# A change to a kernel

A Trainium2 kernel in raw Bass. Each change is traced through the code before it is run; then its result is given, and at the end why.

## The inputs

From the reference program:

~~~python
D_MODEL = 1024
BATCH = 1
SEQ = 256
DEPTH = 2
GRID_W = 64
CTX_LEN = 256
HEAD_DIM = D_MODEL // 16
N_ATT_HEADS = 6
N_ATT_KV = 2
N_NA_HEADS = 4
N_RET_HEADS = 6
ATT_Q = N_ATT_HEADS * HEAD_DIM
ATT_KV = N_ATT_KV * HEAD_DIM
NA_W = N_NA_HEADS * HEAD_DIM
RET_W = N_RET_HEADS * HEAD_DIM
MIX_W = ATT_Q + NA_W + RET_W
IN_COLS = ATT_Q + 2 * ATT_KV + 3 * NA_W + 4 * RET_W
Q_BLOCK = 128
NA_WIN_ROWS = 8
NA_WIN_COLS = 16
RET_CHUNK = 128
ROPE_THETA = 10000.0
N_EXPERTS = 16
N_EXPERT_GROUPS = 4
TOP_GROUPS = 1
TOP_K = 2
D_EXPERT = 512
EPS = 1e-6
NEG_INF = -1e30
kernel_name = 'hybrid_diffusion_trunk'
_drawn_inputs = setup_inputs
def setup_inputs(seed: int = 0) -> dict:
    key = jax.random.key(seed)
    ks = jax.random.split(key, 21)
    nrm = jax.random.normal
    f = jnp.float32
    sd = D_MODEL ** -0.5
    decay_init = jnp.log(2.0 ** (5.0 + jnp.arange(N_RET_HEADS, dtype=f)) - 1.0)
    return {
        'x': nrm(ks[0], (BATCH, SEQ, D_MODEL), f),
        'c': nrm(ks[1], (BATCH, D_MODEL), f),
        'ctx': nrm(ks[2], (BATCH, CTX_LEN, D_MODEL), f),
        'c_ctx': nrm(ks[3], (D_MODEL,), f),
        'w_ada': nrm(ks[4], (DEPTH, D_MODEL, 6 * D_MODEL), f) * (0.5 * sd),
        'b_ada': 0.02 * nrm(ks[5], (DEPTH, 6 * D_MODEL), f),
        'norm1_g': 1.0 + 0.02 * nrm(ks[6], (DEPTH, D_MODEL), f),
        'norm2_g': 1.0 + 0.02 * nrm(ks[7], (DEPTH, D_MODEL), f),
        'w_in': nrm(ks[8], (DEPTH, D_MODEL, IN_COLS), f) * sd,
        'q_norm_g': 1.0 + 0.02 * nrm(ks[9], (DEPTH, HEAD_DIM), f),
        'k_norm_g': 1.0 + 0.02 * nrm(ks[10], (DEPTH, HEAD_DIM), f),
        'na_rpb': 0.1 * nrm(ks[11], (DEPTH, N_NA_HEADS, 2 * NA_WIN_ROWS - 1, 2 * NA_WIN_COLS - 1), f),
        'ret_decay': decay_init[None, None, :] + 0.05 * nrm(ks[12], (DEPTH, 2, N_RET_HEADS), f),
        'mix_g': 1.0 + 0.02 * nrm(ks[13], (DEPTH, MIX_W), f),
        'w_out': nrm(ks[14], (DEPTH, MIX_W, D_MODEL), f) * MIX_W ** -0.5,
        'w_router': nrm(ks[15], (D_MODEL, N_EXPERTS), f) * sd,
        'b_router': 0.01 * nrm(ks[16], (N_EXPERTS,), f),
        'w_exp1': nrm(ks[17], (DEPTH, N_EXPERTS, D_MODEL, D_EXPERT), f) * sd,
        'w_exp3': nrm(ks[18], (DEPTH, N_EXPERTS, D_MODEL, D_EXPERT), f) * sd,
        'w_exp2': nrm(ks[19], (DEPTH, N_EXPERTS, D_EXPERT, D_MODEL), f) * D_EXPERT ** -0.5,
        'final_g': 1.0 + 0.02 * nrm(ks[20], (D_MODEL,), f),
    }
def setup_inputs(seed=0):
    import zlib
    import numpy as np
    out = dict(_drawn_inputs(seed))
    spreads = {}
    factors = {'q_norm_g': 8.0, 'k_norm_g': 8.0, 'na_rpb': 2.988, 'mix_g': 2.745, 'final_g': 2.939}
    for name, (base, spread) in spreads.items():
        noise = np.random.default_rng([zlib.crc32(name.encode()), seed]).standard_normal(out[name].shape)
        drawn = base * np.exp(spread * noise) if base else spread * noise
        out[name] = __import__('jax').numpy.asarray(drawn.astype(out[name].dtype))
    for name, factor in factors.items():
        out[name] = (out[name] * factor).astype(out[name].dtype)
    return out
~~~

## The kernel

This version passes the check below. Parts that the changes do not touch are left out, as marked.

~~~python
from contextlib import ExitStack
import numpy as np
import concourse.bass as bass
from concourse import mybir
F32 = mybir.dt.float32
F32R = mybir.dt.float32r
I32 = mybir.dt.int32
U32 = mybir.dt.uint32
ALU = mybir.AluOpType
ACT = mybir.ActivationFunctionType
X_AXIS = mybir.AxisListType.X
P = 128
D = 1024
DEPTH = 2
KD = D // P
SEQ = 256
CTX = 256
NT = (SEQ + CTX) // P
LT = SEQ // P
HD = 64
GRID_W = 64
IN_COLS = 2944
# ... lines 23 to 27 left out
HALF = 512
# ... lines 29 to 31 left out
N_Q, N_K, N_V = 640, 896, 1152
R_Q, R_K, R_V, R_G = 1408, 1792, 2176, 2560
# ... lines 34 to 39 stand in the diff
ADA_RET = range(6, 12)
ADA_MERGE = [range(12, 14), range(21, 22)]
ADA_ROUTE = [range(14, 16), range(22, 23)]
ADA_SLOTS = [range(16, 20), range(23, 24)]
ADA_COMBINE = range(20, 21)
_ada_first = [0] * (DEPTH * N_ADA)
WIN0, WOUT0, MOE0 = [0] * DEPTH, [0] * DEPTH, [0] * DEPTH
STREAM = [("ada", ADA_START), ("ada", ADA_NORM), ("win", 0), ("ada", ADA_RET), ("ada", ADA_MERGE[0]), ("wout", 0),
          ("ada", ADA_ROUTE[0]), ("ada", ADA_SLOTS[0]), ("moe", 0), ("ada", ADA_COMBINE), ("win", 1),
          ("ada", ADA_MERGE[1]), ("wout", 1), ("ada", ADA_ROUTE[1]), ("ada", ADA_SLOTS[1]), ("moe", 1)]
_b = 0
for _kind, _what in STREAM:
    if _kind == "ada":
        for _job in _what:
            _ada_first[_job] = _b
# ... lines 55 to 66 stand in the diff
    width = win_cols(n)
    if t < q_tiles(l):
        return [(0, width)]
    out = []
    for a, b in ((A_K, N_Q), (N_K, R_Q), (R_K, R_G)):
# ... lines 72 to 81 stand in the diff
    for _what, _count in (("norm1", NT), ("merge", q_tiles(_l)), ("norm2", q_tiles(_l))):
        ROWS_BEFORE[_l, _what] = _n
        _n += _count
PAIRS = {
    "A": [(A_Q + 128 * i, True) for i in range(3)] + [(A_K, False)],
# ... lines 87 to 104 left out
UNITS = [units(l) for l in range(DEPTH)]
UNITS_BEFORE = [0, len(UNITS[0])]
# ... lines 107 to 113 left out
SCORE_BANK = [0, 1, 6]
# ... lines 115 to 155 left out
def trunk(nc, g, out):
    mod_d = nc.dram_tensor("mod_scratch", [DEPTH, 2, 6 * D], F32).ap()
    rpb_d = nc.dram_tensor("rpb_scratch", [DEPTH * 4 * 15, 128], F32).ap()
    near_d = nc.dram_tensor("bias_scratch", [DEPTH * 4 * 15, GRID_W, GRID_W], F32).ap()
    h2_d = [nc.dram_tensor(f"h2_scratch{l}", [q_tiles(l) * P, D], F32).ap() for l in range(DEPTH)]
    slot_d = [nc.dram_tensor(f"slot_token_scratch{l}", [P * SLOT_T[l], 1], U32).ap() for l in range(DEPTH)]
    y_d = [nc.dram_tensor(f"y_scratch{l}", [P * SLOT_T[l], D], F32).ap() for l in range(DEPTH)]
    with ExitStack() as ctx:
        def sb(name, shape, dt=F32):
            return ctx.enter_context(nc.sbuf_tensor("sb_" + name, shape, dt))
        def sem(name):
            return ctx.enter_context(nc.semaphore(name))
# ... lines 168 to 183 stand in the diff
        c_col = sb("c_col", [P, KD, 2])
        w_rt = sb("w_router", [P, KD, N_EXP])
        b_rt = sb("b_router", [P, N_EXP])
        qk_gain = sb("qk_gain", [P, DEPTH, 2, HD])
        lg = sb("log_decay", [P, 4, 2 * DEPTH * N_RH])
        lgt = sb("log_decay_tmp", [P, 2, 2 * DEPTH * N_RH])
        cols = sb("norm_cols", [P, 5, KD])
# ... lines 191 to 201 left out
        rowbuf = R2
# ... lines 203 to 210 left out
        ps = ctx.enter_context(nc.psum_tensor("ps", [P, 8, HALF], F32))
        w_full = [sem(f"w_full{i}") for i in range(RING)]
        w_used = sem("w_used")
        in_c, in_x, in_tables, in_const, in_decay = sem("in_c"), sem("in_x"), sem("in_tables"), sem("in_const"), sem("in_decay")
        in_rpb, rpb_out, bias_spread = sem("in_rpb"), sem("rpb_out"), sem("bias_spread")
        in_brow = [sem(f"in_brow{i}") for i in range(2)]
        mod_out = [sem(f"mod_out{i}") for i in range(2)]
        in_brow_first, mod_out_first = sem("in_brow_first"), sem("mod_out_first")
        in_cols, cols_ready = sem("in_cols"), sem("cols_ready")
        in_rows, in_mix, in_gate, in_bias = sem("in_rows"), sem("in_mix"), sem("in_gate"), sem("in_bias")
# ... lines 221 to 225 left out
        ov_w_in = [sem(f"ov_w_in{l}") for l in range(DEPTH)]
        ov_xg_in = [sem(f"ov_xg_in{l}") for l in range(DEPTH)]
        ov_y_out = [sem(f"ov_y_out{l}") for l in range(DEPTH)]
        fin_in, res_out = sem("fin_in"), sem("res_out")
        dve_step, act_step = sem("dve_step"), sem("act_step")
        pad_zero, eps_set = sem("pad_zero"), sem("eps_set")
        silu_c, decay_u, decay_ready = sem("silu_c"), sem("decay_u"), sem("decay_ready")
# ... lines 233 to 238 stand in the diff
        pair_mm, pair_act, pair_dve = sem("pair_mm"), sem("pair_act"), sem("pair_dve")
        score_mm, max_ready, probs_ready = sem("score_mm"), sem("max_ready"), sem("probs_ready")
# ... lines 241 to 251 left out
        ov_pe = [sem(f"ov_pe{l}") for l in range(DEPTH)]
        ov_act = [sem(f"ov_act{l}") for l in range(DEPTH)]
# ... lines 254 to 260 stand in the diff
            return R3[0:2, 1, (job % 2) * HALF:(job % 2 + 1) * HALF]
        def row_uses(job):
            return (job - N_FIRST) // 2 + 1
# ... lines 264 to 267 left out
        xg = [Z[:, 1024 * i:1024 * (i + 1)] for i in range(2)]
        xgT = [Z[:, 2048 + 1024 * i:3072 + 1024 * i].rearrange("p (k t) -> p k t", k=KD) for i in range(2)]
        s1 = Z[:, 4096:4608]
        act_sb = Z[:, 4608:5120]
# ... lines 272 to 277 stand in the diff
            eng.wait_ge(slots_ready, l + 1)
            n_ov = eng.value_load(ovinfo[0:1, 0:1], min_val=0, max_val=OV_MAX[0])
# ... lines 280 to 289 left out
        def _(sp):
            def load(b, dst, src):
                if b >= RING:
                    sp.wait_ge(w_used, b - RING + 1)
                sp.dma_start(dst, src).then_inc(full(b)[0], 16)
# ... lines 295 to 305 left out
            sp.dma_start(c_raw[:, 0, :], g["c"].rearrange("o (p k) -> p (o k)", k=KD)).then_inc(in_c, 16)
            sp.dma_start(c_raw[:, 1, :], g["c_ctx"].rearrange("(p k) -> p k", k=KD)).then_inc(in_c, 16)
            ada(ADA_START)
            ada(ADA_NORM)
            for l in range(DEPTH):
                for n in range(N_WIN):
                    if l == 0 and n == 0:
# ... lines 313 to 319 stand in the diff
                    ada(ADA_RET)
                ada(ADA_MERGE[l])
                for n in range(N_WOUT):
                    b = WOUT0[l] + n
                    load(b, slot(b).rearrange("p (k c) -> p k c", k=KD),
                         g["w_out"][l].rearrange("(p k) c -> p k c", k=KD)[:, :, n * HALF:(n + 1) * HALF])
# ... lines 326 to 329 left out
                def turn(e, b0, off):
                    for m, src in enumerate((w13(g["w_exp1"], l, e), w2(l, e - 1), w13(g["w_exp3"], l, e))):
                        b = b0 + m
                        sp.wait_ge(w_used, off + b - RING + 1)
                        sp.dma_start(slot(b), src).then_inc(full(b)[0], 16)
# ... lines 335 to 342 left out
                def ov_tile(t, n_ov):
                    eid = sp.value_load(ovinfo[0:1, 1 + t:2 + t], min_val=0, max_val=N_EXP - 1)
                    for m, src in enumerate((w13(g["w_exp1"], l, eid), w13(g["w_exp3"], l, eid), w2(l, eid))):
                        sp.dma_start(ring[:, m, :], src).then_inc(ov_w_in[l], 16)
                    sp.wait_ge(ov_pe[l], 4 * t + 4)
                    sp.nop()
                overflow(sp, l, ov_tile, lambda: sp.wait_ge(w_used, MOE0[l] + N_MOE))
# ... lines 350 to 352 left out
        def _(pe):
            mm, tp = nc.tensor.matmul, nc.tensor.transpose
            def ada(jobs, bank0=0):
                for job in jobs:
# ... lines 357 to 359 left out
                    pe.wait_ge(*full(b))
# ... lines 361 to 363 left out
                    last.then_inc(w_used, 1)
            def rows_transposed(n):
                pe.wait_ge(row_ready, n + 1)
                if n >= 2:
                    pe.wait_ge(rowT_act, n - 1)
                    pe.wait_ge(rowT_dve, n - 1)
                src = rowbuf[:, n % 2, :].rearrange("p (c k) -> p k c", k=KD)
                for half in range(2):
                    for q in range(4):
                        last = tp(ps[:, 2 + 2 * (n % 2) + half, q * P:(q + 1) * P], src[:, 4 * half + q, :], ident)
                    last.then_inc(rowT_mm, 1)
            def projection(l):
                first = ROWS_BEFORE[l, "norm1"]
# ... lines 377 to 402 stand in the diff
                    if job >= 4:
# ... lines 404 to 411 left out
            def attention(l):
                us, before = UNITS[l], UNITS_BEFORE[l]
                def scores(i):
# ... lines 415 to 417 left out
                    bank = ps[:, SCORE_BANK[n % 3], :]
# ... lines 419 to 531 left out
            def moe(l):
# ... lines 533 to 560 left out
                def y(e, i):
# ... lines 562 to 566 left out
                    for k in range(KF):
                        for half in range(2):
# ... lines 569 to 571 left out
                            w_hi, w_lo = w2_hi[:, k % 2, cols], w2_lo[:, k % 2, cols]
# ... lines 573 to 632 left out
            for l in range(DEPTH):
# ... lines 634 to 662 left out
                pe.sem_inc(w_used, N_WOUT)
# ... lines 664 to 676 left out
        NORMS_BEFORE = {(0, "norm1"): 0, (0, "norm2"): NT, (1, "norm1"): NT + q_tiles(0),
                        (1, "norm2"): 2 * NT + q_tiles(0), "final": 2 * NT + q_tiles(0) + q_tiles(1)}
# ... lines 679 to 682 left out
        def _(act):
            A = nc.scalar.activation
            step = [0]
            def square_sqrt(x, dst, k):
                A(dst, x, ACT.Square, accum_out=ss[:, k:k + 1]).then_inc(row_sq, 1)
                act.wait_ge(row_sq, k + 1)
                A(rstd[:, k:k + 1], ss[:, k:k + 1], ACT.Sqrt, bias=eps[:], scale=1.0 / D).then_inc(row_std, 1)
            def norm_stat(l, what, t):
                n, k = ROWS_BEFORE[l, what] + t, NORMS_BEFORE[l, what] + t
                if what == "norm2":
                    act.wait_ge(x_upd, 2 * (NT * l + t + 1))
                elif l:
# ... lines 695 to 700 stand in the diff
            def rows_moved(n, t):
                act.wait_ge(rowT_mm, 2 * n + 1)
                A(T[:, 0:4, t * P:(t + 1) * P], ps[:, 2 + 2 * (n % 2), :].rearrange("p (k c) -> p k c", k=4),
                  ACT.Copy).then_inc(rowT_act, 1)
# ... lines 705 to 715 stand in the diff
                    rows_moved(n + t, t)
                    if t + 2 < count:
                        norm_stat(l, what, t + 2)
            def attention(l):
                us, before = UNITS[l], UNITS_BEFORE[l]
# ... lines 721 to 729 left out
                def transposed_moved(i):
# ... lines 731 to 734 left out
                    A(R2[:, 1, (n % 2) * HALF:(n % 2) * HALF + cols], ps[:, 2 + n % 2, 0:cols],
                      ACT.Copy).then_inc(pT_ev, 1)
# ... lines 737 to 741 left out
            def retention(l):
                lag, ahead = const("lag"), const("ahead")
                def decays(r):
# ... lines 745 to 749 left out
                    A(near, ahead, ACT.Exp, scale=lg[:, 0, f:f + 1]).then_inc(decay_exp, 1)
                    A(far, lag, ACT.Exp, bias=lg[:, 2, f:f + 1], scale=lg[:, 0, f:f + 1]).then_inc(decay_exp, 1)
                    if r:
                        act.wait_ge(w_ready, head)
                    A(T[:, 6, 0:LAGS], behind, ACT.Exp, scale=lg[:, 1, b:b + 1]).then_inc(decay_exp, 1)
                    A(T[:, 7, 0:LAGS], lag, ACT.Exp, bias=lg[:, 2, b:b + 1], scale=lg[:, 1, b:b + 1]).then_inc(decay_exp, 1)
                def moved(r):
                    head, nq = l * N_RH + r, q_tiles(l)
                    act.wait_ge(ro_mm, head + 1)
                    A(z[:, 0:nq, R_Q + HD * r:R_Q + HD * (r + 1)],
                      ps[:, 7 - 2 * (head % 2), 0:nq * HD].rearrange("p (t d) -> p t d", d=HD),
                      ACT.Copy).then_inc(ro_ev, 1)
# ... lines 762 to 772 left out
            def moe(l):
# ... lines 774 to 827 left out
            def ov_tile(l):
                def tile(t, _):
                    act.wait_ge(ov_pe[l], 4 * t + 1)
                    A(xgT[0], ps[:, 4:6, :].rearrange("p b (k c) -> p (b k) c", k=4), ACT.Copy).then_inc(ov_act[l], 1)
                    act.wait_ge(ov_pe[l], 4 * t + 2)
                    A(s1, ps[:, 0, :], ACT.Silu).then_inc(ov_act[l], 1)
                    act.wait_ge(ov_pe[l], 4 * t + 3)
                    A(ov_actT, ps[:, 6, :].rearrange("p (k c) -> p k c", k=KF), ACT.Copy).then_inc(ov_act[l], 1)
                    act.wait_ge(ov_pe[l], 4 * t + 4)
                    A(ybuf[0].rearrange("p (b c) -> p b c", b=2), ps[:, 2:4, :], ACT.Copy).then_inc(ov_act[l], 1)
                return tile
            def combine(l, tiles):
                for t in tiles:
                    act.wait_ge(yg_in[t], 32 * (l + 1))
                    A(yg[t][:, 0, :], yg[t][:, 0, :], ACT.Copy, scale=rw[:, t, 0:1]).then_inc(comb_mul, 1)
# ... lines 843 to 848 left out
            A(c_col[:].rearrange("p k s -> p s k"), c_raw[:], ACT.Silu).then_inc(silu_c, 1)
            act.wait_ge(decay_u, 1)
            A(lgt[:, 0, :], lgt[:, 0, :], ACT.Exp, scale=-1.0).then_inc(decay_u, 1)
            act.wait_ge(in_x, 16 * NT)
            act.wait_ge(eps_set, 1)
            for l in range(DEPTH):
# ... lines 855 to 857 left out
                norm_stat(l, "norm1", 0)
                norm_stat(l, "norm1", 1)
# ... lines 860 to 862 left out
                norm_stat(l, "norm1", 2)
# ... lines 864 to 884 stand in the diff
                        job = l * N_PAIRS + PAIR_FIRST[group] + i
                        if job % 2 == 0:
                            cols = P * (nq if is_q else NT)
                            act.wait_ge(pair_mm, job + 1)
                            A(T[:, PAIR_SLOT[group] + i, 0:cols], ps[:, 2 + job % 4, 0:cols], ACT.Copy,
# ... lines 890 to 904 left out
                for t in range(nq):
# ... lines 906 to 908 left out
                    A(hr[:, t, :], hss[:, t, :], ACT.Sqrt, bias=eps[:], scale=1.0 / HD).then_inc(mg_std, 1)
# ... lines 910 to 915 left out
                A(rtmp[:, 0:nq * N_EXP], rtmp[:, 0:nq * N_EXP], ACT.Exp).then_inc(rt_exp, 1)
# ... lines 917 to 924 left out
        def _(dve):
            V = nc.vector
            step = [0]
            def link(ins):
                step[0] += 1
                ins.then_inc(dve_step, 1)
                dve.wait_ge(dve_step, step[0])
            def tt(o, a, b, op):
                return V.tensor_tensor(o, a, b, op)
# ... lines 934 to 940 left out
            def norm_row(l, what, t):
# ... lines 942 to 946 left out
                tt(rowbuf[:, n % 2, :], rowbuf[:, n % 2, :], rows[2 * s + 1], ALU.add).then_inc(row_ready, 1)
# ... lines 948 to 954 left out
            def scaled_row(l, t):
                n, k = ROWS_BEFORE[l, "norm1"] + t, NORMS_BEFORE[l, "norm1"] + t
                dve.wait_ge(row_std, k + 1)
                link(V.reciprocal(rstd[:, k:k + 1], rstd[:, k:k + 1]))
                V.tensor_scalar(rowbuf[:, n % 2, :], X[:, t, :], rstd[:, k:k + 1], None, ALU.mult).then_inc(row_ready, 1)
# ... lines 960 to 969 stand in the diff
                              ps[:, 3 + 2 * (n % 2), :].rearrange("p (k c) -> p k c", k=4)).then_inc(rowT_dve, 1)
            def ada_moved(jobs, bank0=0):
                for job in jobs:
                    if job < N_FIRST:
                        dve.wait_ge(in_brow_first, 16)
                    else:
                        dve.wait_ge(in_brow[job % 2], 16 * row_uses(job))
                    dve.wait_ge(w_used, ADA_BLOCK[job] + 1)
# ... lines 978 to 1006 left out
                dve.wait_ge(qk_ready, NT * l + t + 1)
# ... lines 1008 to 1016 stand in the diff
                            qk_squares(l, tile)
                    if i == first[3]:
                        dve.wait_ge(qk_std, l + 1)
                        link(V.reciprocal(hr[:, :, 0:8], hr[:, :, 0:8]))
                        for tile in range(LT):
                            qk_norm(l, tile)
                    if i == first[4]:
                        for tile in range(LT, NT):
                            qk_norm(l, tile)
# ... lines 1026 to 1032 stand in the diff
                v = R3[:].rearrange("p a b -> p (a b)").rearrange("p (n k) -> p n k", k=GRID_W)
                tt(v, v, const("mask").unsqueeze(1).to_broadcast([P, 32, GRID_W]), ALU.add).then_inc(bias_ready, 1)
            def pairs_moved(l, group):
                for i, (_, is_q) in enumerate(PAIRS[group]):
# ... lines 1037 to 1045 left out
            def attention(l):
                us, before = UNITS[l], UNITS_BEFORE[l]
# ... lines 1048 to 1065 left out
            def retention(l):
# ... lines 1067 to 1078 left out
                def weighted(r):
                    for j, (_, _, table) in enumerate(jobs):
                        job = RJ_BEFORE[l] + r * nj + j
                        dve.wait_ge(rscore_mm, job + 1)
                        before = r * nj + j - 4
                        if before >= 0:
                            dve.wait_ge(ro_mm, l * N_RH + before // nj + 1)
# ... lines 1086 to 1102 left out
            def merge_row(l, t):
                n = ROWS_BEFORE[l, "merge"] + t
                row = rowbuf[:, n % 2, :]
# ... lines 1106 to 1121 left out
            def routing(l):
# ... lines 1123 to 1166 left out
                chosen, _ = first_of_max(hi1, 4, const("down")[:, 0:4])
# ... lines 1168 to 1221 left out
            def moe(l):
# ... lines 1223 to 1227 left out
                def gated(e, i):
                    n = l * N_EXP + e
                    dve.wait_ge(w_used, i * RING + (moe_block(l, e, 1) + 1))
# ... lines 1231 to 1234 left out
                def y_moved(e, i):
                    n = l * N_EXP + e
                    dve.wait_ge(w_used, i * RING + (moe_block(l, e, 2) + 1))
                    if n >= 2:
                        dve.wait_ge(y_out[e % 2], i * 16 + 16 * (n // 2))
                    V.tensor_copy(ybuf[e % 2][:, HALF:], ps[:, 3, :]).then_inc(y_dve, 1)
                def w2_rests(e, i):
                    n, b = l * N_EXP + e, moe_block(l, e, 2)
                    for u in range(2 * KF):
                        at = slice(u % 2 * HALF, (u % 2 + 1) * HALF)
                        dve.wait_ge(w2_rounded, i * 4 * KF + (2 * KF * n + u + 1))
                        tt(w2_lo[:, u % 4 // 2, at], ring[:, b % RING, u * HALF:(u + 1) * HALF],
                           w2_hi[:, u % 4 // 2, at].bitcast(F32), ALU.subtract).then_inc(w2_split, 1)
                def actT_rest(e, i):
                    n = l * N_EXP + e
                    dve.wait_ge(aT_hi, i * 2 + (n + 1))
                    tt(actT_lo[:, e % 2, :, :].rearrange("p k c -> p (k c)"), ps[:, 6, :],
                       actT_hi[:, e % 2, :, :].rearrange("p k c -> p (k c)").bitcast(F32), ALU.subtract).then_inc(aT_ev, 1)
# ... lines 1253 to 1276 left out
            def combine(l, tiles):
                done = sum(q_tiles(m) for m in range(l))
                dve.wait_ge(in_gate, 32 * (2 * l + 2))
                for t in tiles:
# ... lines 1281 to 1289 stand in the diff
            dve.wait_ge(in_decay, 16)
            x, t0, t1, acc = lg[:, 3, :], lgt[:, 0, :], lgt[:, 1, :], lg[:, 0, :]
# ... lines 1292 to 1307 left out
            for l in range(DEPTH):
# ... lines 1309 to 1316 left out
                    dve.wait_ge(in_const, 16 * N_CONST_LOADS)
                    link(V.tensor_scalar(qk_gain[:, :, 0, :], qk_gain[:, :, 0, :], HD ** -0.5, None, ALU.mult))
# ... lines 1319 to 1335 stand in the diff
                pairs_moved(l, "N")
                attention(l)
# ... lines 1338 to 1355 left out
                dve.wait_ge(in_gate, 32 * (2 * l + 1))
                for job in ADA_MERGE[l]:
                    dve.wait_ge(mod_out[job % 2], 16 * row_uses(job))
# ... lines 1359 to 1388 left out
        def _(pool):
            dma = pool.dma_start
            def bcast(ap, n=P):
                return ap.partition_broadcast(n)
            def brow(job):
                src = g["b_ada"][job // N_ADA, (job % N_ADA) * HALF:(job % N_ADA + 1) * HALF]
                dma(modrow(job), bcast(src, 2)).then_inc(in_brow[job % 2], 16)
            def modulation_out(jobs):
                for job in jobs:
                    pool.wait_ge(ada_ev, job + 1)
                    l, n = job // N_ADA, job % N_ADA
                    dma(mod_d[l, :, n * HALF:(n + 1) * HALF], modrow(job)).then_inc(mod_out[job % 2], 16)
                    pool.wait_ge(mod_out[job % 2], 16 * row_uses(job))
                    if any(first <= job and job + 2 < end for first, end in ADA_RUNS):
                        brow(job + 2)
            def norm_cols(l):
                def column(v):
                    return v.rearrange("(p k) -> p k", k=KD)
                for s in range(2):
                    dma(cols[:, 2 * s, :], column(mod_d[l, s, D:2 * D])).then_inc(in_cols, 16)
                    dma(cols[:, 2 * s + 1, :], column(mod_d[l, s, 0:D])).then_inc(in_cols, 16)
                dma(cols[:, 4, :], column(g["norm1_g"][l])).then_inc(in_cols, 16)
            def norm_rows(l, streams):
                for s in range(streams):
                    dma(rows[2 * s], bcast(mod_d[l, s, 4 * D:5 * D])).then_inc(in_rows, 16)
                    dma(rows[2 * s + 1], bcast(mod_d[l, s, 3 * D:4 * D])).then_inc(in_rows, 16)
# ... lines 1415 to 1421 stand in the diff
                    for r in range(2):
                        for h in range(4):
                            row = (l * 4 + h) * 15 + 7 - (2 * t + r)
                            dma(v[r * GRID_W:(r + 1) * GRID_W, h, t],
                                near_d[row:row + 4].rearrange("k q c -> q k c")).then_inc(in_bias, 16)
            dma(Z[0:2, 0:N_FIRST * HALF], bcast(g["b_ada"][0, 0:N_FIRST * HALF], 2)).then_inc(in_brow_first, 16)
            dma(ids[:], g["ids"]).then_inc(in_const, 16)
            dma(w_rt[:], g["w_router"].rearrange("(p k) e -> p k e", k=KD)).then_inc(in_const, 16)
            dma(b_rt[:], bcast(g["b_router"])).then_inc(in_const, 16)
# ... lines 1431 to 1436 stand in the diff
                dma(mod_d[0, :, a:b], Z[0:2, a:b]).then_inc(mod_out_first, 16)
                pool.wait_ge(mod_out_first, 16 if jobs == ADA_START else 32)
# ... lines 1439 to 1448 stand in the diff
            pool.wait_ge(rpb_out, 16)
            for l in range(DEPTH):
                src = bass.AP(rpb_d.tensor, l * 60 * P + 63, [[P, 60], [-1, GRID_W], [1, GRID_W]])
                dma(near_d[l * 60:(l + 1) * 60], src).then_inc(bias_spread, 16)
# ... lines 1453 to 1458 stand in the diff
                pool.wait_ge(score_mm, UNITS_BEFORE[l] + len(UNITS[l]))
                for job in ADA_MERGE[1] if l else ADA_RET[0:2]:
                    brow(job)
                dma(R3[:, 0, :], bcast(g["mix_g"][l])).then_inc(in_mix, 16)
# ... lines 1463 to 1468 left out
                norm_rows(l, nq // LT)
                for t in range(nq):
                    n = ROWS_BEFORE[l, "norm2"] + t
                    pool.wait_ge(row_ready, n + 1)
# ... lines 1473 to 1480 stand in the diff
                modulation_out(ADA_ROUTE[l])
                pool.wait_ge(slots_ready, l + 1)
# ... lines 1483 to 1489 left out
                dma(slot_tok[:, 0:SLOT_T[l]], slot_d[l].rearrange("(p n) o -> p (n o)", n=SLOT_T[l])).then_inc(slot_in, 16)
# ... lines 1491 to 1496 left out
                def y_store(e):
# ... lines 1498 to 1500 left out
                    dma(y_rows[:, e, :], ybuf[e % 2]).then_inc(y_out[e % 2], 16)
                gather(0, xg[0], xg_in[0])
                gather(1, xg[1], xg_in[1])
# ... lines 1504 to 1511 stand in the diff
                        gather(e, xg[e % 2], xg_in[e % 2])
# ... lines 1513 to 1518 left out
                pool.wait_ge(y_zero, 16 * sum(OV_MAX[:l + 1]))
                def ov_tile(t, _):
                    gather(N_EXP + t, xg[0], ov_xg_in[l])
                    pool.wait_ge(ov_act[l], 4 * t + 4)
                    dma(y_rows[:, N_EXP + t, :], ybuf[0]).then_inc(ov_y_out[l], 16)
# ... lines 1524 to 1533 left out
                else:
                    dma(R3[:, 0, :], bcast(g["final_g"])).then_inc(fin_in, 16)
            for t in range(LT):
                pool.wait_ge(fin_ready, t + 1)
                dma(out[0, t * P:(t + 1) * P], rowbuf[:, t, :]).then_inc(res_out, 16)
            pool.wait_ge(res_out, 16 * LT)
# ... lines 1540 to 1555 left out
~~~

## The check

Each version is built for the chip and then run in the instruction-level simulator with its race detector on. The run must end, and the outputs must be finite and agree with the reference within bounds. A version can fail by a data race, a semaphore race, a deadlock, NaN or inf, wrong values, a read of memory that it has not written, or a refusal by the build. The simulator fills memory that was never written with NaN and refuses most reads of bytes that still belong to an earlier tile.

## Change 1, to the kernel above

~~~diff
--- before.py
+++ after.py
@@ -34,6 +34,7 @@
 OV_MAX = [7, 3]
 SLOT_T = [N_EXP + n for n in OV_MAX]
 RING = 6
+WIN_UNITS = 4
 N_ADA, N_WIN, N_WOUT, N_MOE = 12, 6, 2, 3 * N_EXP
 ADA_START = range(0, 4)
 ADA_NORM = range(4, 6)
@@ -55,12 +56,16 @@
             _b += 1
     else:
         {"win": WIN0, "wout": WOUT0, "moe": MOE0}[_kind][_what] = _b
-        _b += {"win": N_WIN, "wout": N_WOUT, "moe": N_MOE}[_kind]
+        _b += {"win": N_WIN + 1, "wout": N_WOUT, "moe": N_MOE}[_kind]
+HOLES = [w + N_WIN - 1 for w in WIN0]
+assert all(h % RING == RING - 1 for h in HOLES)
 ADA_BLOCK = tuple(_ada_first)
 N_FIRST = 6
 ADA_RUNS = ((6, 14), (14, 21), (21, 22), (22, 24))
 def q_tiles(l):
     return NT if l < DEPTH - 1 else LT
+def win_block(l, n):
+    return WIN0[l] + n + (n == N_WIN - 1)
 def win_cols(n):
     return min(HALF, IN_COLS - n * HALF)
 def needed(l, t, n):
@@ -72,10 +77,12 @@
         a, b = max(a - n * HALF, 0), min(b - n * HALF, width)
         if a < b:
             out.append((a, b))
-    return out
-PROJ = [[(n, t) for n in range(N_WIN) for t in range(NT) if needed(l, t, n)] for l in range(DEPTH)]
+    return [(out[0][0], out[-1][1])] if out else []
+PASSES = [(0, (0, 1)), (0, (2, 3))] + [(n, (0, 1, 2, 3)) for n in range(1, N_WIN)]
+PROJ = [[(n, t) for n, tiles in PASSES for t in tiles if needed(l, t, n)] for l in range(DEPTH)]
 PROJ_BEFORE = [0, len(PROJ[0])]
-PROJ_BANKS = [6, 7, 0, 1]
+def proj_bank(n, t):
+    return (6, 7, 0, 1)[t] if n % 2 == 0 else 2 + t
 ROWS_BEFORE = {}
 _n = 0
 for _l in range(DEPTH):
@@ -168,16 +175,24 @@
         X = sb("x", [P, NT, D])
         with nc.sbuf_tensor("sb_transposed", [P, 8, NT * P], F32) as T:
             pass
+        with nc.sbuf_tensor("sb_h_hi", [P, KD, NT * P], F32R) as h_hi:
+            pass
         w2_hi = sb("w2_hi", [P, 2, D], F32R)
         w2_lo = sb("w2_lo", [P, 2, D], F32R)
         Z = sb("z", [P, NT * IN_COLS])
-        ring = sb("ring", [P, RING, 4096])
+        with nc.sbuf_tensor("sb_ring", [P, RING, 4096], F32) as ring:
+            pass
+        sb("ring_head", [P, RING - 1, 4096])
+        win_hi = sb("win_hi", [P, WIN_UNITS, HALF], F32R)
+        win_lo = sb("win_lo", [P, WIN_UNITS, HALF], F32R)
+        with nc.sbuf_tensor("sb_h_lo", [P, KD, NT * P], F32R) as h_lo:
+            pass
         R1 = sb("r1", [P, 2, 1024])
+        R3 = sb("r3", [P, 2, 1024])
         with nc.sbuf_tensor("sb_r2", [P, 2, 1024], F32) as R2:
             pass
         actT_hi = sb("actT_hi", [P, 2, KF, P], F32R)
         actT_lo = sb("actT_lo", [P, 2, KF, P], F32R)
-        R3 = sb("r3", [P, 2, 1024])
         C = sb("constants", [P, N_CONST])
         ids = sb("ids", [P, SLOT_T[0] + NT], U32)
         c_raw = sb("c_raw", [P, 2, KD])
@@ -233,6 +248,8 @@
         ada_mm, ada_ev = sem("ada_mm"), sem("ada_ev")
         row_sq, row_std, row_ready = sem("row_sq"), sem("row_std"), sem("row_ready")
         rowT_mm, rowT_act, rowT_dve = sem("rowT_mm"), sem("rowT_act"), sem("rowT_dve")
+        h_round, h_split = sem("h_round"), sem("h_split")
+        win_rounded, win_split, win_free = sem("win_rounded"), sem("win_split"), sem("win_free")
         proj_mm, proj_act, proj_dve = sem("proj_mm"), sem("proj_act"), sem("proj_dve")
         qk_ss, qk_std, qk_ready = sem("qk_ss"), sem("qk_std"), sem("qk_ready")
         bias_ready, na_done = sem("bias_ready"), sem("na_done")
@@ -254,7 +271,9 @@
         ov_dve = [sem(f"ov_dve{l}") for l in range(DEPTH)]
         comb_mul, moe_x, fin_ready = sem("comb_mul"), sem("moe_x"), sem("fin_ready")
         def full(b):
-            return w_full[b % RING], 16 * (b // RING + 1)
+            skipped = sum(h < b and h % RING == b % RING for h in HOLES)
+            return w_full[b % RING], 16 * (b // RING + 1 - skipped)
+        rpb_pad = Z[0:120, 4096:4096 + P]
         def modrow(job):
             if job < N_FIRST:
                 return Z[0:2, job * HALF:(job + 1) * HALF]
@@ -272,6 +291,7 @@
         ov_actT = Z[:, 5120:5632].rearrange("p (k t) -> p k t", k=KF)
         ybuf = [Z[:, 6144 + 1024 * i:7168 + 1024 * i] for i in range(2)]
         yg = [Z[:, 2048 * i:2048 * (i + 1)].rearrange("p (k c) -> p k c", k=2) for i in range(NT)]
+        moe_gate = [Z[:, NT * IN_COLS - D * (2 - s):NT * IN_COLS - D * (1 - s)] for s in range(2)]
         rtmp = Z[:, 8192:8192 + 30 * 64 + 64]
         rows = [Z[:, 1024 * i:1024 * (i + 1)] for i in range(5)]
         def overflow(eng, l, tile, ready):
@@ -313,7 +333,7 @@
                         sp.wait_ge(in_cols, 16 * 5)
                     if l and n == 1:
                         sp.wait_ge(yg_in[NT - 1], 32)
-                    b, c = WIN0[l] + n, win_cols(n)
+                    b, c = win_block(l, n), win_cols(n)
                     load(b, slot(b)[:, 0:KD * c].rearrange("p (k c) -> p k c", k=KD),
                          g["w_in"][l].rearrange("(p k) c -> p k c", k=KD)[:, :, n * HALF:n * HALF + c])
                 if l == 0:
@@ -377,26 +397,36 @@
                 rows_transposed(first)
                 rows_transposed(first + 1)
                 pe.wait_ge(ada_ev, (ADA_COMBINE if l else ADA_NORM)[-1] + 1)
-                for i, (n, t) in enumerate(PROJ[l]):
-                    job, b = PROJ_BEFORE[l] + i, WIN0[l] + n
-                    if i < NT:
-                        pe.wait_ge(rowT_act, first + t + 1)
-                        pe.wait_ge(rowT_dve, first + t + 1)
-                    if job >= 4:
-                        pe.wait_ge(proj_act if job % 2 == 0 else proj_dve, (job - 4) // 2 + 1)
-                    pe.wait_ge(*full(b))
-                    w = ring[:, b % RING, 0:KD * win_cols(n)].rearrange("p (k c) -> p k c", k=KD)
-                    bank = ps[:, PROJ_BANKS[job % 4], :]
-                    for lo, hi in needed(l, t, n):
-                        for k in range(KD):
-                            last = mm(bank[:, lo:hi], T[:, k, t * P:(t + 1) * P], w[:, k, lo:hi],
-                                      start=(k == 0), stop=(k == KD - 1))
-                    last.then_inc(proj_mm, 1)
-                    if i in (1, 2):
-                        rows_transposed(first + i + 1)
-                    if i + 1 == len(PROJ[l]) or PROJ[l][i + 1][0] != n:
-                        pe.wait_ge(proj_mm, job + 1)
-                        pe.sem_inc(w_used, 1)
+                job = PROJ_BEFORE[l]
+                for i, (n, tiles) in enumerate(PASSES):
+                    tiles = [t for t in tiles if needed(l, t, n)]
+                    pe.wait_ge(h_split, NT * l + tiles[-1] + 1)
+                    if n >= 2:
+                        before = PROJ_BEFORE[l] + sum(m < n - 1 for m, _ in PROJ[l])
+                        pe.wait_ge(proj_act, (before + 1) // 2)
+                        pe.wait_ge(proj_dve, before // 2)
+                    for k in range(KD):
+                        u = (len(PASSES) * l + i) * KD + k
+                        pe.wait_ge(win_split, u + 1)
+                        w_hi, w_lo = win_hi[:, u % WIN_UNITS, :], win_lo[:, u % WIN_UNITS, :]
+                        for t in tiles:
+                            x_hi, x_lo = h_hi[:, k, t * P:(t + 1) * P], h_lo[:, k, t * P:(t + 1) * P]
+                            for lo, hi in needed(l, t, n):
+                                o = ps[:, proj_bank(n, t), lo:hi]
+                                mm(o, x_hi, w_hi[:, lo:hi], start=(k == 0), stop=False)
+                                mm(o, x_hi, w_lo[:, lo:hi], start=False, stop=False)
+                                last = mm(o, x_lo, w_hi[:, lo:hi], start=False, stop=(k == KD - 1))
+                            if k == KD - 1:
+                                last.then_inc(proj_mm, 1)
+                                job += 1
+                        if k < KD - 1:
+                            last.then_inc(win_free, 1)
+                    if i == 0:
+                        rows_transposed(first + 2)
+                        rows_transposed(first + 3)
+                    else:
+                        pe.wait_ge(proj_mm, job)
+                        pe.sem_inc(w_used, 2 if n == N_WIN - 1 else 1)
             def pairs(l, group):
                 for i, (c0, is_q) in enumerate(PAIRS[group]):
                     job = l * N_PAIRS + PAIR_FIRST[group] + i
@@ -695,6 +725,8 @@
                     act.wait_ge(moe_x, sum(q_tiles(m) for m in range(l - 1)) + t + 1)
                 if n >= 2:
                     act.wait_ge(rowT_mm, 2 * (n - 1))
+                if what == "norm1" and t >= 2:
+                    act.wait_ge(h_split, NT * l + t - 1)
                 if h2_stored(n, n % 2):
                     act.wait_ge(h2_out[n % 2], h2_stored(n, n % 2))
                 square_sqrt(X[:, t, :], rowbuf[:, n % 2, :], k)
@@ -705,11 +737,30 @@
             def cols_moved(l, t):
                 n, s = ROWS_BEFORE[l, "norm1"] + t, 2 * (t // LT)
                 act.wait_ge(cols_ready, l + 1)
-                act.wait_ge(rowT_mm, 2 * n + 1)
+                act.wait_ge(rowT_mm, 2 * n + 2)
+                row = rowbuf[:, n % 2, :].rearrange("p (k c) -> p k c", k=KD)
                 for k in range(4):
-                    last = A(T[:, k, t * P:(t + 1) * P], ps[:, 2 + 2 * (n % 2), k * P:(k + 1) * P], ACT.Identity,
+                    last = A(row[:, k, :], ps[:, 2 + 2 * (n % 2), k * P:(k + 1) * P], ACT.Identity,
                              bias=cols[:, s + 1, k:k + 1], scale=cols[:, s, k:k + 1])
                 last.then_inc(rowT_act, 1)
+                act.wait_ge(rowT_act, n + 1)
+                act.wait_ge(rowT_dve, n + 1)
+                A(h_hi[:, :, t * P:(t + 1) * P], row, ACT.Copy).then_inc(h_round, 1)
+            def win_rounds(l, i):
+                n = PASSES[i][0]
+                b, c = win_block(l, n), win_cols(n)
+                act.wait_ge(*full(b))
+                for k in range(KD):
+                    u = (len(PASSES) * l + i) * KD + k
+                    p, kk = (u - WIN_UNITS) // KD, (u - WIN_UNITS) % KD
+                    if p >= len(PASSES) * l:
+                        if kk < KD - 1:
+                            act.wait_ge(win_free, p * (KD - 1) + kk + 1)
+                        else:
+                            done = sum(len([t for t in tiles if needed(l, t, m)])
+                                       for m, tiles in PASSES[:p - len(PASSES) * l + 1])
+                            act.wait_ge(proj_mm, PROJ_BEFORE[l] + done)
+                    A(win_hi[:, u % WIN_UNITS, 0:c], ring[:, b % RING, k * c:(k + 1) * c], ACT.Copy).then_inc(win_rounded, 1)
             def norm(l, what, count):
                 n = ROWS_BEFORE[l, what]
                 for t in range(count):
@@ -864,21 +915,28 @@
                 cols_moved(l, 1)
                 if l:
                     combine(0, (3,))
+                act.wait_ge(w_used, win_block(l, 0))
+                win_rounds(l, 0)
                 norm_stat(l, "norm1", 3)
                 cols_moved(l, 2)
                 cols_moved(l, 3)
                 if l == 0:
                     act.wait_ge(mod_out_first, 32)
+                    act.wait_ge(rpb_out, 16)
+                win_rounds(l, 1)
+                win_rounds(l, 2)
                 std_after = next(i for i, (n, _) in enumerate(PROJ[l]) if n == 2)
                 for i, (n, t) in enumerate(PROJ[l]):
                     job = PROJ_BEFORE[l] + i
+                    if 1 <= n < N_WIN - 1 and PROJ[l][i - 1][0] != n:
+                        win_rounds(l, n + 2)
                     if i == std_after:
                         act.wait_ge(qk_ss, NT * (l + 1))
                         A(hr[:, :, 0:8], hss[:, :, 0:8], ACT.Sqrt, bias=eps[:], scale=1.0 / HD).then_inc(qk_std, 1)
                     if job % 2 == 0:
                         act.wait_ge(proj_mm, job + 1)
                         for lo, hi in needed(l, t, n):
-                            last = A(z[:, t, n * HALF + lo:n * HALF + hi], ps[:, PROJ_BANKS[job % 4], lo:hi], ACT.Copy)
+                            last = A(z[:, t, n * HALF + lo:n * HALF + hi], ps[:, proj_bank(n, t), lo:hi], ACT.Copy)
                         last.then_inc(proj_act, 1)
                 def pairs_moved(group):
                     for i, (_, is_q) in enumerate(PAIRS[group]):
@@ -960,10 +1018,22 @@
             def cols_moved(l, t):
                 n, s = ROWS_BEFORE[l, "norm1"] + t, 2 * (t // LT)
                 dve.wait_ge(rowT_mm, 2 * n + 2)
+                row = rowbuf[:, n % 2, :].rearrange("p (k c) -> p k c", k=KD)
                 for k in range(4):
-                    last = V.tensor_scalar(T[:, 4 + k, t * P:(t + 1) * P], ps[:, 3 + 2 * (n % 2), k * P:(k + 1) * P],
+                    last = V.tensor_scalar(row[:, 4 + k, :], ps[:, 3 + 2 * (n % 2), k * P:(k + 1) * P],
                                            cols[:, s, 4 + k:5 + k], cols[:, s + 1, 4 + k:5 + k], ALU.mult, ALU.add)
                 last.then_inc(rowT_dve, 1)
+                dve.wait_ge(h_round, NT * l + t + 1)
+                tt(h_lo[:, :, t * P:(t + 1) * P], row, h_hi[:, :, t * P:(t + 1) * P].bitcast(F32),
+                   ALU.subtract).then_inc(h_split, 1)
+            def win_rests(l, i):
+                n = PASSES[i][0]
+                b, c = win_block(l, n), win_cols(n)
+                for k in range(KD):
+                    u = (len(PASSES) * l + i) * KD + k
+                    dve.wait_ge(win_rounded, u + 1)
+                    tt(win_lo[:, u % WIN_UNITS, 0:c], ring[:, b % RING, k * c:(k + 1) * c],
+                       win_hi[:, u % WIN_UNITS, 0:c].bitcast(F32), ALU.subtract).then_inc(win_split, 1)
             def rows_moved(n, t):
                 dve.wait_ge(rowT_mm, 2 * n + 2)
                 V.tensor_copy(T[:, 4:8, t * P:(t + 1) * P],
@@ -1008,9 +1078,14 @@
             def projection(l):
                 if l == 0:
                     dve.wait_ge(mod_out_first, 32)
+                    dve.wait_ge(rpb_out, 16)
+                win_rests(l, 1)
+                win_rests(l, 2)
                 first = {n: next(i for i, (m, _) in enumerate(PROJ[l]) if m == n) for n in range(N_WIN)}
                 for i, (n, t) in enumerate(PROJ[l]):
                     job = PROJ_BEFORE[l] + i
+                    if 1 <= n < N_WIN - 1 and i == first[n]:
+                        win_rests(l, n + 2)
                     if i == first[2]:
                         dve.wait_ge(proj_act, (PROJ_BEFORE[l] + first[1] + 1) // 2)
                         for tile in range(NT):
@@ -1026,7 +1101,7 @@
                     if job % 2 == 1:
                         dve.wait_ge(proj_mm, job + 1)
                         for lo, hi in needed(l, t, n):
-                            last = V.tensor_copy(z[:, t, n * HALF + lo:n * HALF + hi], ps[:, PROJ_BANKS[job % 4], lo:hi])
+                            last = V.tensor_copy(z[:, t, n * HALF + lo:n * HALF + hi], ps[:, proj_bank(n, t), lo:hi])
                         last.then_inc(proj_dve, 1)
             def bias(l):
                 dve.wait_ge(in_bias, 16 * 16 * (l + 1))
@@ -1281,9 +1356,9 @@
                     dve.wait_ge(comb_mul, done + t + 1)
                     y0, y1 = yg[t][:, 0, :], yg[t][:, 1, :]
                     link(V.scalar_tensor_tensor(out=y0, in0=y1, scalar=rw[:, t, 1:2], in1=y0, op0=ALU.mult, op1=ALU.add))
-                    link(tt(y0, y0, R1[:, t // LT, :], ALU.mult))
+                    link(tt(y0, y0, moe_gate[t // LT], ALU.mult))
                     tt(X[:, t, :], X[:, t, :], y0, ALU.add).then_inc(moe_x, 1)
-            V.memset(R3[0:120, 0, 0:P], 0.0).then_inc(pad_zero, 1)
+            V.memset(rpb_pad, 0.0).then_inc(pad_zero, 1)
             V.memset(hss[:], 1.0).then_inc(pad_zero, 1)
             V.memset(eps[:], EPS).then_inc(eps_set, 1)
             nl = 2 * DEPTH * N_RH
@@ -1319,17 +1394,21 @@
                 else:
                     combine(0, (0,))
                     ada_moved(ADA_COMBINE)
+                    dve.wait_ge(mod_out[ADA_COMBINE[-1] % 2], 16 * row_uses(ADA_COMBINE[-1]))
                     norm_cols(1)
                     combine(0, (1,))
                     scaled_row(l, 0)
                     scaled_row(l, 1)
                 for t in range(NT):
                     cols_moved(l, t)
+                    if t == 1:
+                        win_rests(l, 0)
                     if t + 2 < NT:
                         if l:
                             combine(0, (t + 2,))
                         scaled_row(l, t + 2)
                 projection(l)
+                dve.wait_ge(proj_mm, PROJ_BEFORE[l] + len(PROJ[l]))
                 bias(l)
                 V.tensor_scalar(behind, const("lag"), 0.0, None, ALU.min).then_inc(behind_ready, 1)
                 pairs_moved(l, "A")
@@ -1415,7 +1494,7 @@
                 dma(rows[4], bcast(g["norm2_g"][l])).then_inc(in_rows, 16)
             def gates(l, k):
                 for s in range(2):
-                    dma(R1[:, s, :], bcast(mod_d[l, s, (3 * k + 2) * D:(3 * k + 3) * D])).then_inc(in_gate, 16)
+                    dma(moe_gate[s] if k else R1[:, s, :], bcast(mod_d[l, s, (3 * k + 2) * D:(3 * k + 3) * D])).then_inc(in_gate, 16)
             def bias(l):
                 v = R3[:].rearrange("p a b -> p (a b)").rearrange("p (h t k c) -> p h t k c", h=4, t=2, c=GRID_W)
                 for t in range(2):
@@ -1431,6 +1510,10 @@
             for l in range(DEPTH):
                 dma(qk_gain[:, l, 0, :], bcast(g["q_norm_g"][l])).then_inc(in_const, 16)
                 dma(qk_gain[:, l, 1, :], bcast(g["k_norm_g"][l])).then_inc(in_const, 16)
+            pool.wait_ge(pad_zero, 1)
+            dma(rpb_pad[:, 48:79], g["na_rpb"].rearrange("l h r c -> (l h r) c")).then_inc(in_rpb, 16)
+            pool.wait_ge(in_rpb, 16)
+            dma(rpb_d, rpb_pad).then_inc(rpb_out, 16)
             for jobs in (ADA_START, ADA_NORM):
                 a, b = jobs[0] * HALF, (jobs[-1] + 1) * HALF
                 pool.wait_ge(ada_ev, jobs[-1] + 1)
@@ -1439,10 +1522,6 @@
                 if jobs == ADA_START:
                     norm_cols(0)
             pool.wait_ge(row_ready, NT)
-            pool.wait_ge(pad_zero, 1)
-            dma(R3[0:120, 0, 48:79], g["na_rpb"].rearrange("l h r c -> (l h r) c")).then_inc(in_rpb, 16)
-            pool.wait_ge(in_rpb, 16)
-            dma(rpb_d, R3[0:120, 0, 0:P]).then_inc(rpb_out, 16)
             pool.wait_ge(in_const, 16 * N_CONST_LOADS)
             for l in range(DEPTH):
                 dma(slot_d[l].rearrange("(p n) o -> p (n o)", n=SLOT_T[l]), ids[:, 0:SLOT_T[l]]).then_inc(slot_zero, 16)
@@ -1453,6 +1532,7 @@
             for l in range(DEPTH):
                 nq = q_tiles(l)
                 pool.wait_ge(bias_spread, 32)
+                pool.wait_ge(proj_mm, PROJ_BEFORE[l] + len(PROJ[l]))
                 bias(l)
                 for t in range(OV_MAX[l]):
                     dma(y_d[l].rearrange("(p n) d -> p n d", n=SLOT_T[l])[:, N_EXP + t, :], g["zeros"]).then_inc(y_zero, 16)
@@ -1473,8 +1553,6 @@
                     dma(h2_d[l][t * P:(t + 1) * P], rowbuf[:, n % 2, :]).then_inc(h2_out[n % 2], 16)
                 for job in (ADA_ROUTE[0] if l == 0 else range(22, 24)):
                     brow(job)
-                if l == 0:
-                    gates(0, 1)
                 pool.wait_ge(rt_mm, l + 1)
                 for i in range(2):
                     pool.wait_ge(h2_out[i], h2_stored(ROWS_BEFORE[l, "norm2"] + nq, i))
@@ -1504,8 +1582,7 @@
                 modulation_out(ADA_SLOTS[l][2:])
                 if l == 0:
                     norm_cols(1)
-                else:
-                    gates(1, 1)
+                gates(l, 1)
                 for e in range(N_EXP):
                     if e >= 2:
                         pool.wait_ge(xT_mm, 2 * (l * N_EXP + e - 1))
~~~

### Trace

1. The diff in order.
 - `WIN_UNITS`, a `HOLES` block per `win` group, `win_block`: ring numbering, `w_full`, `w_used`.
 - `needed` returns one merged range; `PASSES`, `PROJ`, `proj_bank`: PSUM banks 6,7,0,1 for even n, 2..5 for odd n.
 - SBUF overlays: `h_hi` over `T`; `win_hi`/`win_lo` over ring slot 5; `h_lo` over `R1` and the moved `R3`.
 - New semaphores `h_round`, `h_split`, `win_rounded`, `win_split`, `win_free`; `full` subtracts holes.
 - `rpb_pad` in Z; `moe_gate` at the end of Z.
 - PE projection as three F32R products per k; ACT `cols_moved`/`win_rounds`; DVE `cols_moved`/`win_rests`; added waits on `rpb_out`, `mod_out`, `proj_mm`.
 - Pool: rpb traffic moved earlier, `bias` behind `proj_mm`, `gates(l, 1)` later.

2. Does the hole assert hold? Blocks: ada 0..5, win 6..10, hole 11, last win 12, RET 13..18, MERGE 19..20, wout 21..22, ROUTE 23..24, SLOTS 25..28, moe 29..76, COMBINE 77, win 78..82, hole 83, last 84. 11 % 6 = 5 and 83 % 6 = 5, so it holds. `full(17)` = 16*(3-1) = 32, the second real load of slot 5. `full(89)` = 16*(15-2). The counts agree.

3. Overlay sizes per partition. `ring` is 6*16 KiB; `ring_head` covers 80 KiB and `win_hi` + `win_lo` are 8 + 8 KiB, exactly slot 5. `h_lo` is 16 KiB = `R1` + `R3`. `h_hi` is 16 KiB = `w2_hi` + `w2_lo`. `R2` still covers `actT_hi`/`actT_lo`. Total space does not grow.

4. Can slot 5 weights collide with `win_hi`? Its last users before projection are blocks 5 and 77; ACT has `act.wait_ge(w_used, win_block(l, 0))` = 6 and 78, so both are released. The next loader, block 17, waits `w_used` >= 12. After n = 4 the count is 11, and n = 5 adds 2 after `pe.wait_ge(proj_mm, job)`. Closed, likewise for block 89 (84 needed, 83 after n = 4).

5. Is a ring block freed before ACT and DVE have read it? PE's last product of a pass needs `win_split` of its last unit, which follows both reads; `w_used` follows `proj_mm`. Block 12 waits for 7, given at the end of pass 1, not pass 0. That matches n = 0 being read twice.

6. Unit reuse. u = 4 gives p = 0, kk = 0, `win_free` >= 1. u = 11 gives kk = 7 and `proj_mm` >= 2. In layer 1, u = 60 gives p = 7, `win_free` >= 50; layer 0 leaves 49, so this is the first new one. Units 56..59 skip the wait but follow `w_used` >= 78. DVE's `win_lo` write follows ACT's `win_rounded`, so it inherits the wait.

7. Does the start deadlock? PE transposes rows 0 and 1. In each `cols_moved` ACT waits `rowT_act` and DVE's `rowT_dve` and raises `h_round`; DVE waits `h_round` and raises `h_split`. ACT's `norm_stat` 2 needs `h_split` 1, already on its way. ACT rounds pass 0, DVE does `win_rests(l, 0)` at t = 1, and PE pass 0 needs only `h_split` 2. Then DVE's `scaled_row(l, 3)` follows ACT's `norm_stat` 3, and PE transposes rows 2 and 3. Every wait has its producer ahead.

8. Middle trip: `win_rounds(l, n + 2)` at the first tile of n. Pass 3 (n = 2) needs `before` = 4 jobs, `proj_act` 2 and `proj_dve` 2; both engines have emptied n = 0 by then. At n = 2, ACT rounds pass 4 before waiting on `qk_ss`, and DVE does `win_rests` 4 before the squares; PE pass 4 needs only n <= 1. For n = 4, pass 6 needs n <= 3, already emptied by both. No cycle.

9. Is `rowbuf` overwritten too soon? Transposed columns go into it after `rowT_mm` 2n+2, both halves. The next square on that half waits `h_split`, hence after DVE's subtraction. The reads close.

10. PSUM accumulation: the Trainium skill (PSUM) says a first matmul clears has_written over the whole bank and quadrants it writes. With two ranges open in one bank, the k-outer order would lose sums. `needed` now returns one range: layer 1, t = 2, n = 1 gives (0, 512). One group per bank, so the sums survive; layer 1, n = 5 has tiles 0 and 1 only, making 22 jobs.

11. Banks 2..5 are new to projection. Entering n = 1, the row transposes are emptied, since pass 1 waited `h_split` for tile 3. Leaving n = 5, can `pairs` write `ps[:, 2 + job % 4, ...]` while ACT or DVE still empties n = 5? The Trainium skill (PSUM) makes that overlap a collision. The printed part of `pairs` shows only `if job >= 4:`. The waits between projection and pairs are left out. DVE's `qk_norm` precedes its own n = 5 copies, so its finish alone would not cover this. The Q/K inputs must be awaited by some PE wait; whether it is the full `proj_act`/`proj_dve` count is not visible. An open point, without printed failure.

12. Z and R overlays. `rpb_pad` 4096..4223 lies in tile 1's z; ACT and DVE wait `rpb_out` before any z copy, and the initial modulation ends at 3072. `moe_gate` at 9728..11775 overlaps `rtmp` (to 10175), but `gates(l, 1)` now follows `pool.wait_ge(slots_ready, l + 1)`; any routing read later than that signal is unseen. Layer 1 z tile 3 is written only after `combine(0, (3,))`, which precedes `scaled_row(l, 3)`.

13. `h_lo` over `R3`: COMBINE job 20 sits at `R3[0:2, 1, 0:512]`; DVE waits `mod_out[0]` >= 128 before writing `h_lo`. `bias(l)` into R3 waits `proj_mm` for all jobs. `brow` and `mix_g` follow `score_mm`. `behind` follows DVE's added `proj_mm` wait. `T` is rewritten only after `pair_mm`, behind all projection reads. The waits fit each overlay.

14. Operands: ACT and DVE write F32R SBUF tiles, PE reads them, and outputs span at most 512 columns in one bank. Dropping only the lo-lo product loses little accuracy.

15. Forecast: ring numbering, unit reuse, PSUM groups and overlays close on printed lines. The riskiest new access is projection's use of banks 2..5 ahead of `pairs`; on entry `h_split` closes it, on exit it depends on unseen waits. A pass is likeliest, with a bank race the main alternative.

Verdict before the run: it passes the check (chance of passing: 72 in 100).

### Result

The version passed the check.

## Why change 1 passed

A near version failed with a data race:

~~~text
RaceCondition: Single-core race (core 0)
WRITE(sb_r2) without proper synchronization with prior op READ(sb_r2) which is PE instruction #53, but this WRITE is only synchronized with PE instructions through #52.
Prior Instruction I-615 :  PE Matmult out=[dt.float32@ps_set+1536:[[4096, 128], [1, 128]]] in=[dt.float32@sb_constants_set:[[1504, 128], [1, 128]], dt.float32@sb_r2_set+4:[[2048, 128], [8, 128]]] start_tensor_calc=True stop_tensor_calc=True is_transpose=True tile_size=(128, 128) tile_position=(0, 0) 
[cut]
~~~

From that version to this one (the hunks that bear on the fault; 6 others are left out):

~~~diff
--- before.py
+++ after.py
@@ -738,5 +738,5 @@
                 n, s = ROWS_BEFORE[l, "norm1"] + t, 2 * (t // LT)
                 act.wait_ge(cols_ready, l + 1)
-                act.wait_ge(rowT_mm, 2 * n + 1)
+                act.wait_ge(rowT_mm, 2 * n + 2)
                 row = rowbuf[:, n % 2, :].rearrange("p (k c) -> p k c", k=KD)
                 for k in range(4):
~~~

The easiest place to break is ACT's `cols_moved`. Before the change its results went to `T`, so `rowT_mm` at `2 * n + 1`, the first half of the transposes, was enough. Now `last = A(row[:, k, :], ...)` writes back into `rowbuf`, the source of those transposes. That source is viewed `"p (c k) -> p k c"`, a stride of 8 elements: each transpose reads across the whole 1024-element row. ACT's four writes, elements 0 to 511, therefore overlap what the second half still reads.

The line that keeps it right is `act.wait_ge(rowT_mm, 2 * n + 2)`. The near version had `2 * n + 1`. Its message fits: the read is a transpose from `sb_r2_set+4` with step 8, so k = 4, the first of half 1, into `ps_set+1536`, bank 3 (3 * 512), as for an even n. The write is synchronized only through PE #52, likely the last transpose of half 0, and misses #53. The message as cut does not name the writing instruction; ACT's `cols_moved` is likely, since DVE's already waits `2 * n + 2`.

The rule, that a write must be ordered after every earlier read of the same bytes, is the message's. The Trainium skill (architecture overview) says engines run in parallel and synchronize only through semaphores.

The trace in hindsight. The forecast was right. Step 9 decided it: it asked whether `rowbuf` is overwritten too soon and closed on `rowT_mm` 2n+2, "both halves", the value the near version lacked. Step 15 ranked another access, banks 2 to 5, as riskiest.



Step 11 rested on left-out lines: the waits between projection's last copies and `pairs`. Step 12 left open a routing read after `slots_ready`, also unseen. The pass shows that the race detector found nothing at either place; it settles nothing about the chip. Step 13 on `T` and step 2's block count also lean partly on left-out lines.

To carry over. When a change makes an engine write its result back into the buffer another engine is reading, recheck that its wait covers the last of those reads, through their strides, and not only the read that produced its own input.
